# A change to a kernel

A Trainium2 kernel in raw Bass. Each change is traced through the code before it is run; then its result is given, and at the end why.

## The inputs

From the reference program:

~~~python
D_MODEL = 1024
BATCH = 1
SEQ = 256
DEPTH = 1
HEAD_DIM = 64
DIL_GROUPS = ((128, 1), (512, 4), (2048, 16))
N_DIL_GROUPS = 3
DIL_HEADS = 4
MOBA_HEADS = 8
MOBA_BLOCK = 256
MOBA_TOPK = 3
MOBA_Q_CHUNK = 16
N_SELF_HEADS = N_DIL_GROUPS * DIL_HEADS + MOBA_HEADS
REL_BUCKETS = 32
REL_MAX_DIST = 2048
N_MEM = 256
CROSS_HEADS = 4
CROSS_HEAD_DIM = 128
PEER_HEADS = 8
PEER_N_KEYS = 128
PEER_N_EXPERTS = PEER_N_KEYS * PEER_N_KEYS
PEER_KEY_DIM = 256
PEER_TOPK = 16
PEER_TOKEN_CHUNK = 128
RMS_EPS = 1e-6
NEG_INF = -1e30
DIL_WIDTH = N_DIL_GROUPS * 3 * DIL_HEADS * HEAD_DIM
MOBA_WIDTH = 3 * MOBA_HEADS * HEAD_DIM
GATE_WIDTH = 2 * D_MODEL
IN_COLS = DIL_WIDTH + MOBA_WIDTH + GATE_WIDTH
kernel_name = 'hybrid_dilated_moba_peer_layer'
_drawn_inputs = setup_inputs
def setup_inputs(seed: int = 0) -> dict:
    key = jax.random.key(seed)
    ks = jax.random.split(key, 20)
    f32 = jnp.float32
    D = D_MODEL
    def nrm(k, shape, scale):
        return jax.random.normal(k, shape, f32) * scale
    def gain(k, shape):
        return 1.0 + 0.05 * jax.random.normal(k, shape, f32)
    wa = DIL_HEADS * HEAD_DIM
    wb = MOBA_HEADS * HEAD_DIM
    wc = CROSS_HEADS * CROSS_HEAD_DIM
    return {
        'x': nrm(ks[0], (BATCH, SEQ, D), 1.0),
        'mem': nrm(ks[1], (BATCH, N_MEM, D), 1.0),
        'rel_bias': nrm(ks[2], (REL_BUCKETS, N_SELF_HEADS), 0.5),
        'g_mix': gain(ks[3], (DEPTH, D)),
        'w_in': nrm(ks[4], (DEPTH, D, IN_COLS), D ** -0.5),
        'b_gate': nrm(ks[5], (DEPTH, GATE_WIDTH), 0.02),
        'w_branch_a': nrm(ks[6], (DEPTH, wa, D), wa ** -0.5),
        'w_branch_b': nrm(ks[7], (DEPTH, wb, D), wb ** -0.5),
        'w_out': nrm(ks[8], (DEPTH, D, D), D ** -0.5),
        'g_cross': gain(ks[9], (DEPTH, D)),
        'g_mem': gain(ks[10], (DEPTH, D)),
        'w_q_cross': nrm(ks[11], (DEPTH, D, wc), D ** -0.5),
        'w_kv_cross': nrm(ks[12], (DEPTH, D, 2 * wc), D ** -0.5),
        'w_o_cross': nrm(ks[13], (DEPTH, wc, D), wc ** -0.5),
        'g_ffn': gain(ks[14], (DEPTH, D)),
        'w_q_peer': nrm(ks[15], (DEPTH, D, PEER_HEADS * PEER_KEY_DIM), D ** -0.5),
        'peer_sub_keys': nrm(ks[16], (DEPTH, 2, PEER_N_KEYS, PEER_KEY_DIM // 2), (PEER_KEY_DIM // 2) ** -0.5),
        'peer_u': nrm(ks[17], (DEPTH, PEER_N_EXPERTS, D), D ** -0.5),
        'peer_v': nrm(ks[18], (DEPTH, PEER_N_EXPERTS, D), 0.5),
        'g_final': gain(ks[19], (D,)),
    }
def setup_inputs(seed=0):
    import zlib
    import numpy as np
    out = dict(_drawn_inputs(seed))
    spreads = {}
    factors = {'b_gate': 5.849, 'g_cross': 2.932}
    for name, (base, spread) in spreads.items():
        noise = np.random.default_rng([zlib.crc32(name.encode()), seed]).standard_normal(out[name].shape)
        drawn = base * np.exp(spread * noise) if base else spread * noise
        out[name] = jnp.asarray(drawn.astype(out[name].dtype))
    for name, factor in factors.items():
        out[name] = (out[name] * factor).astype(out[name].dtype)
    return out
~~~

## The kernel

This version passes the check below. Parts that the changes do not touch are left out, as marked.

~~~python
from contextlib import ExitStack
import numpy as np
import concourse.bass as bass
from concourse import mybir
ALU = mybir.AluOpType
ACT = mybir.ActivationFunctionType
AX = mybir.AxisListType
F32 = mybir.dt.float32
F32R = mybir.dt.float32r
U32 = mybir.dt.uint32
P = 128
D = 1024
S = 256
TILES = S // P
CHUNKS = D // P
# ... lines 16 to 18 left out
SELF_HEADS = DIL_HEADS * DIL_GROUPS + MOBA_HEADS
SOFTMAXES = DIL_HEADS + MOBA_HEADS
CROSS_HEADS, CROSS_DIM = 4, 128
PEER_HEADS, PEER_KEYS, TOPK = 8, 128, 16
# ... lines 23 to 27 left out
PAIRS = sum(n * w for _, n, w in PAIR_ROWS)
PANEL = 2048
PANELS = ([f"qkv{j}" for j in range(15)] + [f"gate{j}" for j in range(8)]
          + ["branch_a", "branch_b0", "branch_b1", "kv0", "kv1"] + [f"out{j}" for j in range(4)] + ["kv2", "kv3"]
          + [f"qcross{j}" for j in range(2)] + [f"ocross{j}" for j in range(2)]
          + [f"qpeer{j}" for j in range(PEER_HEADS)])
RAW_RING = 2
SPLIT_RING = 3
RING = 8
GROUP = 2
# ... lines 38 to 43 stand in the diff
        return [g * DIL_HEADS + r for g in range(DIL_GROUPS)]
    return [DIL_HEADS * DIL_GROUPS + r - DIL_HEADS]
def self_slots(r):
# ... lines 47 to 52 stand in the diff
        order.append((name, engine))
    for c in range(4):
        add(f"turn_mix{c}", "both")
    add("line", "dve")
    add("keys", "act")
    for j in range(15):
        add(f"qkv{j}", "act")
# ... lines 60 to 78 stand in the diff
        add(f"out{j}", "dve")
    add("kv2", "act")
    add("kv3", "act")
    for c in range(4):
        add(f"turn_cross{c}", "both")
    for j in range(2):
        add(f"qcross{j}", "act")
    for h in range(CROSS_HEADS):
        add(f"cross_score{h}", "act")
    for h in range(CROSS_HEADS + 1):
        if h < CROSS_HEADS:
# ... lines 90 to 97 stand in the diff
    for h in range(PEER_HEADS + 1):
        if h < PEER_HEADS:
            add(f"qpeer{h}", "act")
        if h >= 1:
            add(f"key_score{h - 1}", "act")
    return order
PRODUCTS = product_order()
PLACE = {name: n for n, (name, _) in enumerate(PRODUCTS)}
TAKER = {name: "dve" if e == "both" else e for name, e in PRODUCTS}
def taken_count(name):
    return sum(1 for other, _ in PRODUCTS[:PLACE[name] + 1] if TAKER[other] == TAKER[name])
def high_count(name):
    return sum(1 for _, e in PRODUCTS[:PLACE[name] + 1] if e == "both")
def last_product_of_panel(panel):
    return {"branch_a": "branchA3", "branch_b0": "branchB1", "branch_b1": "branchB3",
            "ocross0": "ocross0_1", "ocross1": "ocross1_1"}.get(panel, panel)
def build(nc, x_in, mem_in, rel_bias, panels, keys_in, experts, gain_cols, gain_rows, ident_in,
          onehot_in, mask_in, iota_in, out):
    with ExitStack() as ctx:
        def sb(name, shape, dt=F32):
            return ctx.enter_context(nc.sbuf_tensor(name, shape, dt))
        def sem(name):
            return ctx.enter_context(nc.semaphore(name))
        line_dram = nc.dram_tensor("line_scratch", [P, SELF_HEADS, LINE_PAD], F32)
        x = sb("x", [P, TILES, D])
        raw = sb("raw", [P, RAW_RING, PANEL])
        w_hi = sb("w_hi", [P, SPLIT_RING, PANEL], F32R)
        w_lo = sb("w_lo", [P, SPLIT_RING, PANEL], F32R)
        h_hi = sb("h_hi", [P, CHUNKS, S], F32R)
        h_lo = sb("h_lo", [P, CHUNKS, S], F32R)
        o_hi = sb("o_hi", [P, CHUNKS, S], F32R)
        o_lo = sb("o_lo", [P, CHUNKS, S], F32R)
        ident = sb("ident", [P, P])
        gains = sb("gains", [P, 48])
        half_b = sb("half_b", [P, 16])
        iota = sb("iota", [P, PAIRS])
        keysT = sb("keysT", [P, 2, PEER_KEYS])
        qpT = sb("qpT", [P, 2, 2, S])
        work = sb("work", [P, TOPK * PAIRS])
        neg_max = sb("neg_max", [P, SOFTMAXES, TILES])
        row_max = sb("row_max", [P, SOFTMAXES, TILES])
        row_sum = sb("row_sum", [P, SOFTMAXES, TILES])
# ... lines 140 to 143 left out
        c_inv = sb("c_inv", [P, CROSS_HEADS, TILES])
        sumsq = sb("sumsq", [P, 5, TILES])
# ... lines 146 to 151 stand in the diff
        ranked_i = sb("ranked_i", [P, 2, TOPK], U32)
        pairs = sb("pairs", [P, 2, PAIRS])
# ... lines 154 to 163 left out
        gate = sb("gate", [P, TOPK])
# ... lines 165 to 179 left out
        bias = part(7680, SELF_HEADS, S)
        probs = part(12800, SELF_HEADS, 384)
        gates = part(0, 2 * CHUNKS, S)
        probsT = part(7680, 8, 384)
        mix_xn = part(16896, TILES, D)
# ... lines 185 to 189 left out
        mem_rows = part(20480, TILES, D)
        qcT = part(0, CROSS_HEADS, S)
        c_probs = part(1024, CROSS_HEADS, TILES * S)
        c_probsT = part(3072, 2, TILES * S)
        cross_xn = part(5120, TILES, D)
# ... lines 195 to 201 stand in the diff
        h_rows = part(20480, TILES, D)
        g_ffn_row = part(11264, D)
# ... lines 204 to 209 stand in the diff
        panel_in = [sem(f"panel_in{i}") for i in range(RAW_RING)]
        w_hi_ready = sem("w_hi_ready")
        w_lo_ready = sem("w_lo_ready")
# ... lines 213 to 217 left out
        product_ready = sem("product_ready")
        taken = {"act": sem("taken_act"), "dve": sem("taken_dve")}
        sumsq_ready = sem("sumsq_ready")
# ... lines 221 to 224 left out
        half_b_ready = sem("half_b_ready")
# ... lines 226 to 232 left out
        merged_sum = sem("merged_sum")
        merged_hi = sem("merged_hi")
        merged_ready = sem("merged_ready")
# ... lines 236 to 252 left out
        out_done = sem("out_done")
        def bank(name):
# ... lines 255 to 261 stand in the diff
        block = ctx.enter_context(nc.Block())
        @block.sync
        def _(sp):
            def load_panel(n):
                if n >= RAW_RING:
                    sp.wait_ge(w_lo_ready, n - RAW_RING + 1)
# ... lines 268 to 283 stand in the diff
                load_panel(n)
                if name == "qkv4":
                    sp.wait_ge(taken["dve"], taken_count("line"))
                    sp.dma_start(line_dram.ap().rearrange("q h c -> h q c"),
                                 line[0:SELF_HEADS].unsqueeze(1).to_broadcast([SELF_HEADS, P, LINE_PAD])
                                 ).then_inc(line_out, 16)
                if name == "qkv7":
                    sp.wait_ge(line_out, 16)
                    sp.dma_start(bias, bass.AP(line_dram, P - 1, [[SELF_HEADS * LINE_PAD - 1, P],
# ... lines 293 to 299 stand in the diff
            for t in range(TILES):
                sp.wait_ge(final_ready, t + 1)
                sp.dma_start(out[0, t * P:(t + 1) * P, :], x[:, t, :]).then_inc(out_done, 16)
            sp.wait_ge(out_done, 16 * TILES)
        @block.tensor
        def _(pe):
            def begin(name):
                n = PLACE[name]
                if n >= BANKS:
                    before = PRODUCTS[n - BANKS][0]
                    pe.wait_ge(taken[TAKER[before]], taken_count(before))
                return bank(name)
            def panel(name):
                n = PANELS.index(name)
                pe.wait_ge(w_lo_ready, n + 1)
                return w_hi[:, n % SPLIT_RING, :], w_lo[:, n % SPLIT_RING, :]
# ... lines 316 to 321 left out
            def turn(stage, xn):
                pe.wait_ge(xn_ready, NORM[stage] + 1)
                for c in range(4):
                    b = begin(f"turn_{stage}{c}")
                    for k in range(2):
                        for t in range(TILES):
                            mm = pe.transpose(b[:, k * S + t * P:k * S + (t + 1) * P],
                                              xn[:, t, (2 * c + k) * P:(2 * c + k + 1) * P], ident[:])
                    mm.then_inc(product_ready, 1)
            def channels_by_tokens(name, acts_t):
                w = panel(name)
                b = begin(name)
                for blk in range(2):
                    for k in range(CHUNKS):
                        at = k * S + blk * P
                        mm = split_product(b[:, blk * S:(blk + 1) * S], cut(w, slice(None), slice(at, at + P)),
                                           cut(acts_t, slice(None), k, slice(None)), k == 0, k == CHUNKS - 1)
                mm.then_inc(product_ready, 1)
            def tokens_by_channels(name, acts_t):
                w = panel(name)
                b = begin(name)
                for t in range(TILES):
                    for k in range(CHUNKS):
                        mm = split_product(b[:, t * S:(t + 1) * S],
                                           cut(acts_t, slice(None), k, slice(t * P, (t + 1) * P)),
                                           cut(w, slice(None), slice(k * S, (k + 1) * S)), k == 0, k == CHUNKS - 1)
                mm.then_inc(product_ready, 1)
            def all_taken(name):
                for e in ("act", "dve"):
                    count = sum(1 for other, _ in PRODUCTS[:PLACE[name] + 1] if TAKER[other] == e)
                    if count:
# ... lines 353 to 360 stand in the diff
                      start=True, stop=True).then_inc(product_ready, 1)
            b = begin("keys")
            for p in range(2):
                mm = pe.transpose(b[:, p * P:(p + 1) * P], keys_rows[:, p, :], ident[:])
            mm.then_inc(product_ready, 1)
            all_taken("turn_mix3")
            for j in range(15):
                if j in VALUE_PANELS:
                    tokens_by_channels(f"qkv{j}", h)
                else:
                    channels_by_tokens(f"qkv{j}", h)
            all_taken("qkv14")
            for r in range(SOFTMAXES):
                for s, head in zip(self_slots(r), self_softmax_heads(r)):
                    b = begin(f"score{s}")
                    lo = HEAD_DIM * (head % 2)
                    q = qT[lo:lo + HEAD_DIM, head // 2, :]
# ... lines 378 to 385 stand in the diff
                    for s in self_slots(r):
                        b = begin(f"probs_t{s}")
# ... lines 388 to 393 stand in the diff
                    lo = HEAD_DIM * ((r - 1) % 2)
                    heads = self_softmax_heads(r - 1)
                    for i, head in enumerate(heads):
                        pt = probsT[:, self_slots(r - 1)[i] % 8, :]
                        v = vv[:, :, head * HEAD_DIM:(head + 1) * HEAD_DIM]
                        pe.matmul(b[lo:lo + HEAD_DIM, 0:S], v[:, 0, :], pt[:, 0:S], start=(i == 0), stop=False)
# ... lines 400 to 405 stand in the diff
                    w = panel("branch_a" if branch == "A" else f"branch_b{c // 2}")
                    width = PANEL // chunks
                    b = begin(f"branch{branch}{c}")
                    for i in range(2):
                        col = (2 * c + i) * P % width
                        for k in range(chunks):
                            at = k * width + col
                            mm = split_product(b[:, i * S:(i + 1) * S], cut(w, slice(None), slice(at, at + P)),
# ... lines 414 to 428 stand in the diff
                channels_by_tokens(f"qcross{j}", h)
            all_taken("qcross1")
            for n in range(CROSS_HEADS):
# ... lines 432 to 435 left out
                mm.then_inc(product_ready, 1)
            for n in range(CROSS_HEADS + 1):
                if n < CROSS_HEADS:
                    b = begin(f"cross_probs_t{n}")
                    pe.wait_ge(c_probs_ready, n + 1)
                    for m in range(TILES):
                        for t in range(TILES):
                            mm = pe.transpose(b[:, m * S + t * P:m * S + (t + 1) * P],
                                              c_probs[:, n, t * S + m * P:t * S + (m + 1) * P], ident[:])
                    mm.then_inc(product_ready, 1)
                if n >= 1:
                    b = begin(f"cross_o{n - 1}")
                    all_taken(f"cross_probs_t{n - 1}")
                    for m in range(TILES):
                        mm = pe.matmul(b[:, 0:S], cV[:, m, (n - 1) * P:n * P],
                                       c_probsT[:, (n - 1) % 2, m * S:(m + 1) * S],
# ... lines 452 to 460 stand in the diff
                                           cut(w, slice(None), slice(k * 512, (k + 1) * 512)),
                                           k == 0, k == CROSS_HEADS - 1)
                    mm.then_inc(product_ready, 1)
            turn("ffn", ffn_xn)
            all_taken("turn_ffn3")
            def use_group(u, t, g):
                pe.wait_ge(diag_ready, u * (TOPK // GROUP) + (g + 1))
                for s in range(g * GROUP, (g + 1) * GROUP):
                    for half in range(2):
                        at = D + half * 512
                        mm = pe.matmul(y[:, t, half * 512:(half + 1) * 512], diag[:, s % DIAGS, :],
                                       ring[:, s % RING, at:at + 512], start=False, stop=False,
                                       skip_group_check=True)
                    mm.then_inc(slot_free, 1)
            for n in range(PEER_HEADS + 1):
# ... lines 476 to 484 left out
                if n >= 1:
                    b = begin(f"key_score{n - 1}")
                    all_taken(f"qpeer{n - 1}")
                    for t in range(TILES):
                        for p in range(2):
                            mm = pe.matmul(b[:, (2 * t + p) * P:(2 * t + p + 1) * P],
                                           qpT[:, (n - 1) % 2, p, t * P:(t + 1) * P], keysT[:, p, :],
                                           start=True, stop=True)
                    mm.then_inc(product_ready, 1)
                for g in FIRST_UNIT[n]:
                    use_group(0, 0, g)
            with pe.Fori(1, PEER_HEADS) as u:
                for g in range(TOPK // GROUP):
                    use_group(u, 0, g)
            with pe.Fori(PEER_HEADS, UNITS) as u:
                for g in range(TOPK // GROUP):
                    use_group(u, 1, g)
# ... lines 502 to 515 stand in the diff
            def took(instruction):
                instruction.then_inc(taken["act"], 1)
            def squares(stage, rows):
                n = NORM[stage]
                for t in range(TILES):
                    if stage == "mix":
                        act.wait_ge(x_loaded[t], 16)
                    nc.scalar.activation(y[:, t, :], rows[:, t, :], ACT.Square,
                                         accum_out=sumsq[:, n, t:t + 1]).then_inc(sumsq_ready, 1)
            def roots(stage):
# ... lines 526 to 531 stand in the diff
                    for k in range(2):
                        i = nc.scalar.activation(dst[:, 2 * c + k, :], b[:, k * S:(k + 1) * S], ACT.Copy,
                                                 scale=gains[:, gain + 2 * c + k:gain + 2 * c + k + 1])
# ... lines 535 to 545 stand in the diff
                pace(f"qkv{j}")
# ... lines 547 to 552 stand in the diff
                for t in range(TILES):
                    pr = probs[:, s0:s0 + n, t * P:t * P + (t + 1) * P]
# ... lines 555 to 587 stand in the diff
            squares("cross", x)
            roots("cross")
            for j in range(2, 4):
                pace(f"kv{j}")
                b = take(f"kv{j}")
                took(copy_kv(nc.scalar.copy, j, b, ckT, cV))
            turned("cross", h_hi, 2 * CHUNKS)
            for j in range(2):
                pace(f"qcross{j}")
                b = take(f"qcross{j}")
                took(nc.scalar.copy(qcT[:, 2 * j:2 * j + 2, :].rearrange("p a b -> p (a b)"), b))
            for h in range(CROSS_HEADS):
                b = take(f"cross_score{h}")
                act.wait_ge(c_neg_ready, h + 1)
                for t in range(TILES):
                    i = nc.scalar.activation(c_probs[:, h, t * S:(t + 1) * S], b[:, t * S:(t + 1) * S], ACT.Exp,
# ... lines 604 to 616 stand in the diff
                act.wait_ge(top_ready, n)
                nc.scalar.activation(top_exp[:], top[:], ACT.Exp, bias=neg_top[:, 0:1],
                                     accum_out=top_sum[:, 0:1]).then_inc(top_exp_ready, 1)
# ... lines 620 to 623 left out
            by_unit = scores.rearrange("p (t h k) -> p t h k", t=TILES, h=PEER_HEADS)
            for h in range(PEER_HEADS + 1):
                if h < PEER_HEADS:
                    pace(f"qpeer{h}")
                    b = take(f"qpeer{h}")
# ... lines 629 to 642 left out
            def final_squares(t):
                nc.scalar.activation(x[:, t, :], y[:, t, :], ACT.Square,
                                     accum_out=sumsq[:, NORM["final"], t:t + 1]).then_inc(sumsq_ready, 1)
                act.wait_ge(meansq_ready, NORM["final"] + t + 1)
                nc.scalar.activation(root[:, NORM["final"], t:t + 1], meansq[:, NORM["final"], t:t + 1],
                                     ACT.Sqrt).then_inc(root_ready, 1)
            act.wait_ge(slot_free, RING + PEER_HEADS * TOPK)
# ... lines 650 to 655 left out
        def _(dve):
            def take(name):
                dve.wait_ge(product_ready, PLACE[name] + 1)
                return bank(name)
# ... lines 660 to 673 stand in the diff
                nc.vector.tensor_scalar(meansq[:, n, :], sumsq[:, n, :], 1.0 / D, EPS, ALU.mult, ALU.add
                                        ).then_inc(meansq_ready, 1)
# ... lines 676 to 678 left out
            def normalise(stage, rows, xn):
                inverse_roots(stage)
                for t in range(TILES):
                    i = nc.vector.tensor_scalar(xn[:, t, :], rows[:, t, :], rstd[:, NORM[stage], t:t + 1], None,
                                                ALU.mult)
                i.then_inc(xn_ready, 1)
            def turned(stage, hi, lo, gain):
                for c in range(4):
                    b = take(f"turn_{stage}{c}")
                    dve.wait_ge(high_ready, high_count(f"turn_{stage}{c}"))
                    for k in range(2):
                        n = 2 * c + k
                        i = nc.vector.scalar_tensor_tensor(lo[:, n, :], b[:, k * S:(k + 1) * S],
                                                           gains[:, gain + n:gain + n + 1],
# ... lines 693 to 707 stand in the diff
                dve.wait_ge(row_inv_ready, r + 1)
                s0, n = self_slots(r)[0], len(self_slots(r))
                for t in range(TILES):
                    pr = probs[:, s0:s0 + n, t * P:t * P + (t + 1) * P]
                    i = nc.vector.tensor_scalar(pr, pr, row_inv[:, r, t:t + 1], None, ALU.mult)
                i.then_inc(probs_ready, 1)
            dve.wait_ge(bias_in, 16)
            for r in range(SOFTMAXES):
                s0, n = self_slots(r)[0], len(self_slots(r))
                for s, head in zip(self_slots(r), self_softmax_heads(r)):
                    b = take(f"score{s}")
                    nc.vector.scalar_tensor_tensor(probs[:, s, 0:P], b[:, 0:P], HEAD_DIM ** -0.5,
                                                   bias[:, head, P:S], ALU.mult, ALU.add)
                    took(nc.vector.scalar_tensor_tensor(probs[:, s, P:3 * P], b[:, P:3 * P], HEAD_DIM ** -0.5,
                                                        bias[:, head, :], ALU.mult, ALU.add))
                dve.wait_ge(taken["dve"], taken_count(f"score{s}"))
# ... lines 724 to 726 left out
                i.then_inc(row_max_ready, 1)
# ... lines 728 to 774 stand in the diff
                pace(f"out{j}")
                b = take(f"out{j}")
                xs = x[:, :, j * S:(j + 1) * S]
                took(nc.vector.tensor_tensor(xs, xs, b.rearrange("p (t c) -> p t c", t=TILES), ALU.add))
            normalise("cross", x, cross_xn)
            pace("kv2")
            pace("kv3")
            turned("cross", h_hi, h_lo, 2 * CHUNKS)
            pace("qcross0")
            pace("qcross1")
            for h in range(CROSS_HEADS):
                b = take(f"cross_score{h}")
# ... lines 787 to 791 left out
            for h in range(CROSS_HEADS + 2):
                if h < CROSS_HEADS:
                    dve.wait_ge(taken["act"], taken_count(f"cross_score{h}"))
                    nc.vector.reciprocal(c_inv[:, h, :], c_sum[:, h, :]).then_inc(c_inv_ready, 1)
                    dve.wait_ge(c_inv_ready, h + 1)
                    for t in range(TILES):
                        pr = c_probs[:, h, t * S:(t + 1) * S]
                        i = nc.vector.tensor_scalar(pr, pr, c_inv[:, h, t:t + 1], None, ALU.mult)
                    i.then_inc(c_probs_ready, 1)
                if 1 <= h <= CROSS_HEADS:
                    b = take(f"cross_probs_t{h - 1}")
                    if h >= 3:
                        dve.wait_ge(product_ready, PLACE[f"cross_o{h - 3}"] + 1)
                    took(nc.vector.tensor_copy(c_probsT[:, (h - 1) % 2, :], b))
                if h >= 2:
                    b = take(f"cross_o{h - 2}")
# ... lines 808 to 816 stand in the diff
            normalise("ffn", x, ffn_xn)
            turned("ffn", h_hi, h_lo, 3 * CHUNKS)
            dve.wait_ge(rows_in, 16)
            dve.wait_ge(xn_ready, NORM["ffn"] + 1)
            for t in range(TILES):
                i = nc.vector.tensor_tensor(h_rows[:, t, :], ffn_xn[:, t, :], g_ffn_row, ALU.mult)
            i.then_inc(h_rows_ready, 1)
            STEPS = 14
            def route(u, first_head_scores=None):
# ... lines 826 to 831 left out
                if first_head_scores is not None:
                    dve.wait_ge(taken["act"], first_head_scores)
# ... lines 834 to 847 left out
                at = 0
# ... lines 849 to 871 left out
            def gate_weights(u):
# ... lines 873 to 875 left out
                nc.vector.tensor_scalar(gate[:], top_exp[:], top_inv[:, 0:1], None, ALU.mult).then_inc(gate_step, 1)
# ... lines 877 to 898 left out
            for h in range(PEER_HEADS + 1):
                if h < PEER_HEADS:
                    pace(f"qpeer{h}")
                if h == FIRST_SOFTMAX:
# ... lines 903 to 914 stand in the diff
                use_unit(u, 0)
            with dve.Fori(PEER_HEADS, UNITS - 1) as u:
                gate_weights(u)
                route(u + 1)
                use_unit(u, 1)
            def finish(t):
                n = NORM["final"]
                dve.wait_ge(sumsq_ready, TILES * n + t + 1)
                nc.vector.tensor_scalar(meansq[:, n, t:t + 1], sumsq[:, n, t:t + 1], 1.0 / D, EPS, ALU.mult, ALU.add
# ... lines 924 to 927 left out
                nc.vector.scalar_tensor_tensor(x[:, t, :], y[:, t, :], rstd[:, n, t:t + 1], g_final_row,
                                               ALU.mult, ALU.mult).then_inc(final_ready, 1)
# ... lines 930 to 934 left out
        @block.gpsimd
# ... lines 936 to 943 stand in the diff
                    wait_apart(pool, slot_free, u * TOPK + (s + 1))
# ... lines 945 to 952 left out
def copy_kv(copy, j, b, ckT, cV):
    if j < 2:
        return copy(ckT[:, 2 * j:2 * j + 2, :].rearrange("p a b -> p (a b)"), b)
# ... lines 956 to 981 left out
    for at in range(LINE):
# ... lines 983 to 992 left out
    return np.eye(P, dtype=np.float32), onehot, mask, iota
# ... lines 994 to 996 left out
def kernel(**inputs):
# ... lines 998 to 1001 left out
    kv = column_panels(a["w_kv_cross"][0])
# ... lines 1003 to 1008 left out
    gain_cols = np.concatenate([a[g].reshape(-1, P).T for g in ("g_mem", "g_mix", "g_cross", "g_ffn", "b_gate")], axis=1)
    ident, onehot, mask, iota = shape_constants()
# ... lines 1011 to 1025 left out
~~~

## The check

Each version is built for the chip and then run in the instruction-level simulator with its race detector on. The run must end, and the outputs must be finite and agree with the reference within bounds. A version can fail by a data race, a semaphore race, a deadlock, NaN or inf, wrong values, a read of memory that it has not written, or a refusal by the build. The simulator fills memory that was never written with NaN and refuses most reads of bytes that still belong to an earlier tile.

## Change 1, to the kernel above

~~~diff
--- before.py
+++ after.py
@@ -38,6 +38,7 @@
 DIAGS = 4
 FIRST_UNIT = [[], [], [], [0], [1], [2], [3], [4], [5, 6, 7]]
 FIRST_SOFTMAX = 1
+SECOND_ROUTE = 5
 BANKS = 4
 def self_softmax_heads(r):
     if r < DIL_HEADS:
@@ -47,6 +48,8 @@
     if r < DIL_HEADS:
         return [r * DIL_GROUPS + g for g in range(DIL_GROUPS)]
     return [DIL_HEADS * DIL_GROUPS + r - DIL_HEADS]
+GATE_AFTER_SCORES = {3: 0, 7: 1}
+GATE_AFTER_TURN = {1: 2, 3: 3, 5: 4, 7: 5, 9: 6, 11: 7}
 def product_order():
     order = []
     def add(name, engine):
@@ -60,19 +63,21 @@
     for r in range(SOFTMAXES):
         for s in self_slots(r):
             add(f"score{s}", "dve")
-    for j in range(8):
-        add(f"gate{j}", "act")
+        if r in GATE_AFTER_SCORES:
+            add(f"gate{GATE_AFTER_SCORES[r]}", "act")
     for r in range(SOFTMAXES + 1):
         if r < SOFTMAXES:
             for s in self_slots(r):
                 add(f"probs_t{s}", ("act", "dve")[s % 2])
+        if r in GATE_AFTER_TURN:
+            add(f"gate{GATE_AFTER_TURN[r]}", "act")
         if r >= 1:
             add(f"self_o{r - 1}", "both")
+    for c in range(4):
+        add(f"turn_mem{c}", "both")
     for branch in "AB":
         for c in range(4):
             add(f"branch{branch}{c}", "dve")
-    for c in range(4):
-        add(f"turn_mem{c}", "both")
     add("kv0", "act")
     add("kv1", "act")
     for j in range(4):
@@ -90,8 +95,8 @@
             add(f"cross_probs_t{h}", "dve")
         if h >= 1:
             add(f"cross_o{h - 1}", "both")
-    for j in range(2):
-        for t in range(TILES):
+    for t in range(TILES):
+        for j in range(2):
             add(f"ocross{j}_{t}", "dve")
     for c in range(4):
         add(f"turn_ffn{c}", "both")
@@ -146,6 +151,7 @@
         meansq = sb("meansq", [P, 5, TILES])
         root = sb("root", [P, 5, TILES])
         rstd = sb("rstd", [P, 5, TILES])
+        spare = sb("spare", [P, 1])
         key_cur = sb("key_cur", [P, 2, PEER_KEYS])
         key_rest = sb("key_rest", [P, 2, PEER_KEYS])
         ranked = sb("ranked", [P, 2, 2, TOPK])
@@ -195,7 +201,6 @@
         ffn_xn = part(7168, TILES, D)
         ckT = part(9216, CROSS_HEADS, S)
         cV = part(10240, TILES, CROSS_HEADS * CROSS_DIM)
-        merged = work[:, 0:3 * S].rearrange("p (n c) -> p n c", n=3)
         pick = work[:].rearrange("p (k c) -> p k c", k=TOPK)
         ring = part(0, RING, 2 * D)
         scores = arena[:, 16384:16384 + TILES * PEER_HEADS * 2 * PEER_KEYS]
@@ -204,6 +209,7 @@
         g_final_row = raw[:, (len(PANELS) - 2) % RAW_RING, 0:D]
         ps = ctx.enter_context(nc.psum_tensor("ps", [P, BANKS, 512], F32))
         y = ctx.enter_context(nc.psum_tensor("y", [P, TILES, D], F32))
+        first_in = sem("first_in")
         small_in = sem("small_in")
         x_loaded = [sem(f"x_loaded{t}") for t in range(TILES)]
         mem_loaded = sem("mem_loaded")
@@ -255,7 +261,13 @@
             return ps[:, PLACE[name] % BANKS, :]
         NORM = {"mix": 0, "mem": 1, "cross": 2, "ffn": 3, "final": 4}
         UNITS = TILES * PEER_HEADS
-        SMALL = 7
+        SMALL = 5
+        def gate_pair(j):
+            if j in GATE_AFTER_SCORES.values():
+                return qpT[:, j, :, :]
+            return gates[:, 2 * j:2 * j + 2, :]
+        def merged(c):
+            return gates[:, c:c + 2, :]
         def wait_apart(eng, semaphore, value):
             eng.wait_ge(semaphore, value)
             eng.nop(nofuse=True)
@@ -268,16 +280,16 @@
                 sp.dma_start(raw[:, n % RAW_RING, :], panels[n]).then_inc(panel_in[n % RAW_RING], 16)
             for t in range(TILES):
                 sp.dma_start(x[:, t, :], x_in[0, t * P:(t + 1) * P, :]).then_inc(x_loaded[t], 16)
+            sp.dma_start(ident[:], ident_in).then_inc(first_in, 16)
+            sp.dma_start(gains[:], gain_cols).then_inc(first_in, 16)
             load_panel(0)
-            sp.dma_start(ident[:], ident_in).then_inc(small_in, 16)
-            sp.dma_start(gains[:], gain_cols).then_inc(small_in, 16)
             load_panel(1)
-            sp.dma_start(mem_rows, mem_in.rearrange("b (t p) d -> p (b t) d", p=P)).then_inc(mem_loaded, 16)
             sp.dma_start(iota[:], iota_in).then_inc(small_in, 16)
             sp.dma_start(rel_sb[0:rel_bias.shape[0]], rel_bias).then_inc(small_in, 16)
             sp.dma_start(onehot[0:rel_bias.shape[0]], onehot_in).then_inc(small_in, 16)
             sp.dma_start(line_mask[0:SELF_HEADS], mask_in).then_inc(small_in, 16)
             sp.dma_start(keys_rows, keys_in.rearrange("p k c -> k p c")).then_inc(small_in, 16)
+            sp.dma_start(mem_rows, mem_in.rearrange("b (t p) d -> p (b t) d", p=P)).then_inc(mem_loaded, 16)
             for n, name in enumerate(PANELS):
                 if n < RAW_RING:
                     continue
@@ -293,7 +305,7 @@
                                                                   [LINE_PAD, SELF_HEADS], [1, S]])
                                  ).then_inc(bias_in, 16)
                 if name == "qcross0":
-                    sp.wait_ge(merged_ready, CHUNKS)
+                    sp.wait_ge(merged_ready, CHUNKS // 2)
                     sp.dma_start(g_ffn_row, gain_rows[0:1].to_broadcast([P, D])).then_inc(rows_in, 16)
             sp.wait_ge(w_lo_ready, len(PANELS) - 1)
             sp.dma_start(g_final_row, gain_rows[1:2].to_broadcast([P, D])).then_inc(final_row_in, 16)
@@ -353,8 +365,9 @@
                         pe.wait_ge(taken[e], count)
             h = (h_hi, h_lo)
             o = (o_hi, o_lo)
+            pe.wait_ge(first_in, 32)
+            turn("mix", mix_xn)
             pe.wait_ge(small_in, 16 * SMALL)
-            turn("mix", mix_xn)
             nb = rel_bias.shape[0]
             b = begin("line")
             pe.matmul(b[0:SELF_HEADS, 0:LINE_PAD], rel_sb[0:nb], onehot[0:nb],
@@ -378,8 +391,8 @@
                     k = kT[lo:lo + HEAD_DIM, head // 2, :]
                     pe.matmul(b[:, 0:P], q[:, 0:P], k[:, 0:P], start=True, stop=True)
                     pe.matmul(b[:, P:3 * P], q[:, P:S], k, start=True, stop=True).then_inc(product_ready, 1)
-            for j in range(8):
-                channels_by_tokens(f"gate{j}", h)
+                if r in GATE_AFTER_SCORES:
+                    channels_by_tokens(f"gate{GATE_AFTER_SCORES[r]}", h)
             for r in range(SOFTMAXES + 1):
                 if r < SOFTMAXES:
                     pe.wait_ge(probs_ready, r + 1)
@@ -388,6 +401,8 @@
                         for i in range(3):
                             mm = pe.transpose(b[:, i * P:(i + 1) * P], probs[:, s, i * P:(i + 1) * P], ident[:])
                         mm.then_inc(product_ready, 1)
+                if r in GATE_AFTER_TURN:
+                    channels_by_tokens(f"gate{GATE_AFTER_TURN[r]}", h)
                 if r >= 1:
                     b = begin(f"self_o{r - 1}")
                     all_taken(f"probs_t{self_slots(r - 1)[-1]}")
@@ -400,6 +415,7 @@
                         mm = pe.matmul(b[lo:lo + HEAD_DIM, P:S], v[:, 1, :], pt[:, S:3 * P],
                                        start=False, stop=(i == len(heads) - 1))
                     mm.then_inc(product_ready, 1)
+            turn("mem", mem_rows)
             all_taken(f"self_o{SOFTMAXES - 1}")
             for branch, first_chunk, chunks in (("A", 0, 2), ("B", 2, 4)):
                 for c in range(4):
@@ -414,15 +430,14 @@
                                                cut(o, slice(None), first_chunk + k, slice(None)),
                                                k == 0, k == chunks - 1)
                     mm.then_inc(product_ready, 1)
-            turn("mem", mem_rows)
             all_taken("turn_mem3")
             for j in range(2):
-                channels_by_tokens(f"kv{j}", o)
-            pe.wait_ge(merged_ready, CHUNKS)
+                channels_by_tokens(f"kv{j}", h)
+            pe.wait_ge(merged_ready, CHUNKS // 2)
             for j in range(4):
-                tokens_by_channels(f"out{j}", h)
+                tokens_by_channels(f"out{j}", o)
             for j in range(2, 4):
-                tokens_by_channels(f"kv{j}", o)
+                tokens_by_channels(f"kv{j}", h)
             turn("cross", cross_xn)
             all_taken("turn_cross3")
             for j in range(2):
@@ -452,9 +467,9 @@
                                        start=(m == 0), stop=(m == TILES - 1))
                     mm.then_inc(product_ready, 1)
             all_taken(f"cross_o{CROSS_HEADS - 1}")
-            for j in range(2):
-                w = panel(f"ocross{j}")
-                for t in range(TILES):
+            for t in range(TILES):
+                for j in range(2):
+                    w = panel(f"ocross{j}")
                     b = begin(f"ocross{j}_{t}")
                     for k in range(CROSS_HEADS):
                         mm = split_product(b, cut(o, slice(None), k, slice(t * P, (t + 1) * P)),
@@ -502,14 +517,15 @@
         @block.scalar
         def _(act):
             split = [0]
+            def split_panel(n):
+                act.wait_ge(panel_in[n % RAW_RING], 16 * (n // RAW_RING + 1))
+                if n >= SPLIT_RING:
+                    act.wait_ge(product_ready, PLACE[last_product_of_panel(PANELS[n - SPLIT_RING])] + 1)
+                nc.scalar.copy(w_hi[:, n % SPLIT_RING, :], raw[:, n % RAW_RING, :]).then_inc(w_hi_ready, 1)
+                split[0] += 1
             def pace(name):
                 while split[0] <= min(PANELS.index(name) + 2, len(PANELS) - 1):
-                    n = split[0]
-                    act.wait_ge(panel_in[n % RAW_RING], 16 * (n // RAW_RING + 1))
-                    if n >= SPLIT_RING:
-                        act.wait_ge(product_ready, PLACE[last_product_of_panel(PANELS[n - SPLIT_RING])] + 1)
-                    nc.scalar.copy(w_hi[:, n % SPLIT_RING, :], raw[:, n % RAW_RING, :]).then_inc(w_hi_ready, 1)
-                    split[0] += 1
+                    split_panel(split[0])
             def take(name):
                 act.wait_ge(product_ready, PLACE[name] + 1)
                 return bank(name)
@@ -526,6 +542,8 @@
                 n = NORM[stage]
                 act.wait_ge(meansq_ready, n + 1)
                 nc.scalar.activation(root[:, n, :], meansq[:, n, :], ACT.Sqrt).then_inc(root_ready, 1)
+            def load_sqrt_table():
+                nc.scalar.activation(spare[:, 0:1], row_sum[:, 0, 0:1], ACT.Sqrt)
             def turned(stage, dst, gain):
                 for c in range(4):
                     b = take(f"turn_{stage}{c}")
@@ -535,11 +553,13 @@
                     i.then_inc(high_ready, 1)
             squares("mix", x)
             roots("mix")
+            act.wait_ge(first_in, 32)
+            split_panel(0)
+            turned("mix", h_hi, CHUNKS)
+            split_panel(1)
             act.wait_ge(mem_loaded, 16)
             squares("mem", mem_rows)
             roots("mem")
-            act.wait_ge(small_in, 16 * SMALL)
-            turned("mix", h_hi, CHUNKS)
             b = take("keys")
             took(nc.scalar.copy(keysT[:].rearrange("p a b -> p (a b)"), b[:, 0:2 * P]))
             for j in range(15):
@@ -547,6 +567,14 @@
                 b = take(f"qkv{j}")
                 took(copy_qkv(nc.scalar.copy, j, b, qT, kT, vv))
             act.wait_ge(half_b_ready, 1)
+            def take_gate(j):
+                pace(f"gate{j}")
+                b = take(f"gate{j}")
+                for k in range(2):
+                    at = 2 * j + k
+                    i = nc.scalar.activation(gate_pair(j)[:, k, :], b[:, k * S:(k + 1) * S], ACT.Tanh,
+                                             bias=half_b[:, at:at + 1], scale=0.5)
+                took(i)
             for r in range(SOFTMAXES):
                 s0, n = self_slots(r)[0], len(self_slots(r))
                 act.wait_ge(neg_max_ready, r + 1)
@@ -555,33 +583,32 @@
                     i = nc.scalar.activation(pr, pr, ACT.Exp, bias=neg_max[:, r, t:t + 1],
                                              accum_out=row_sum[:, r, t:t + 1])
                 i.then_inc(exp_ready, 1)
-            for j in range(8):
-                pace(f"gate{j}")
-                b = take(f"gate{j}")
-                for k in range(2):
-                    i = nc.scalar.activation(gates[:, 2 * j + k, :], b[:, k * S:(k + 1) * S], ACT.Tanh,
-                                             bias=half_b[:, 2 * j + k:2 * j + k + 1], scale=0.5)
-                took(i)
-            pace("branch_a")
+                if r in GATE_AFTER_SCORES:
+                    take_gate(GATE_AFTER_SCORES[r])
             for r in range(SOFTMAXES + 1):
                 if r < SOFTMAXES:
                     for s in self_slots(r):
                         if TAKER[f"probs_t{s}"] == "act":
                             b = take(f"probs_t{s}")
                             took(nc.scalar.copy(probsT[:, s % 8, :], b[:, 0:384]))
+                if r in GATE_AFTER_TURN:
+                    take_gate(GATE_AFTER_TURN[r])
                 if r >= 1:
                     b = take(f"self_o{r - 1}")
                     self_o_high(nc.scalar.copy, r - 1, b, o_hi).then_inc(high_ready, 1)
+            turned("mem", h_hi, 0)
+            pace("branch_a")
             pace("branch_b0")
             pace("branch_b1")
-            for c in range(CHUNKS):
-                act.wait_ge(merged_sum, c + 1)
-                nc.scalar.copy(h_hi[:, c, :], merged[:, c % 3, :]).then_inc(merged_hi, 1)
-            turned("mem", o_hi, 0)
+            act.wait_ge(product_ready, PLACE["branchB3"] + 1)
+            for c in range(0, CHUNKS, 2):
+                act.wait_ge(merged_sum, c // 2 + 1)
+                nc.scalar.copy(o_hi[:, c:c + 2, :], merged(c)).then_inc(merged_hi, 1)
             for j in range(2):
                 pace(f"kv{j}")
                 b = take(f"kv{j}")
                 took(copy_kv(nc.scalar.copy, j, b, ckT, cV))
+            load_sqrt_table()
             for j in range(4):
                 pace(f"out{j}")
             act.wait_ge(taken["dve"], taken_count("out3"))
@@ -604,13 +631,16 @@
                                              bias=c_neg[:, h, t:t + 1], scale=CROSS_DIM ** -0.5,
                                              accum_out=c_sum[:, h, t:t + 1])
                 took(i)
+            load_sqrt_table()
             for h in range(CROSS_HEADS):
                 b = take(f"cross_o{h}")
                 nc.scalar.copy(o_hi[:, h, :], b[:, 0:S]).then_inc(high_ready, 1)
             for j in range(2):
                 pace(f"ocross{j}")
-            act.wait_ge(taken["dve"], taken_count("ocross1_1"))
-            squares("ffn", x)
+            for t in range(TILES):
+                act.wait_ge(taken["dve"], taken_count(f"ocross1_{t}"))
+                nc.scalar.activation(y[:, t, :], x[:, t, :], ACT.Square,
+                                     accum_out=sumsq[:, NORM["ffn"], t:t + 1]).then_inc(sumsq_ready, 1)
             roots("ffn")
             turned("ffn", h_hi, 3 * CHUNKS)
             def expert_softmax(n):
@@ -660,14 +690,15 @@
             def took(instruction):
                 instruction.then_inc(taken["dve"], 1)
             split = [0]
+            def split_panel(n):
+                dve.wait_ge(w_hi_ready, n + 1)
+                nc.vector.tensor_tensor(w_lo[:, n % SPLIT_RING, :], raw[:, n % RAW_RING, :],
+                                        w_hi[:, n % SPLIT_RING, :].bitcast(F32), ALU.subtract
+                                        ).then_inc(w_lo_ready, 1)
+                split[0] += 1
             def pace(name):
                 while split[0] <= min(PANELS.index(name) + 2, len(PANELS) - 1):
-                    n = split[0]
-                    dve.wait_ge(w_hi_ready, n + 1)
-                    nc.vector.tensor_tensor(w_lo[:, n % SPLIT_RING, :], raw[:, n % RAW_RING, :],
-                                            w_hi[:, n % SPLIT_RING, :].bitcast(F32), ALU.subtract
-                                            ).then_inc(w_lo_ready, 1)
-                    split[0] += 1
+                    split_panel(split[0])
             def inverse_roots(stage):
                 n = NORM[stage]
                 dve.wait_ge(sumsq_ready, TILES * (n + 1))
@@ -693,15 +724,18 @@
                                                            hi[:, n, :].bitcast(F32), ALU.mult, ALU.subtract)
                     took(i)
             normalise("mix", x, mix_xn)
-            normalise("mem", mem_rows, mem_rows)
+            dve.wait_ge(first_in, 32)
+            nc.vector.tensor_scalar(half_b[:], gains[:, 32:48], 0.5, None, ALU.mult).then_inc(half_b_ready, 1)
+            split_panel(0)
+            turned("mix", h_hi, h_lo, CHUNKS)
             dve.wait_ge(small_in, 16 * SMALL)
-            nc.vector.tensor_scalar(half_b[:], gains[:, 32:48], 0.5, None, ALU.mult).then_inc(half_b_ready, 1)
-            turned("mix", h_hi, h_lo, CHUNKS)
             b = take("line")
             took(nc.vector.tensor_tensor(line[0:SELF_HEADS], b[0:SELF_HEADS, 0:LINE_PAD], line_mask[0:SELF_HEADS],
                                          ALU.add))
             for j in range(15):
                 pace(f"qkv{j}")
+                if j == 1:
+                    normalise("mem", mem_rows, mem_rows)
             def self_inverse(r):
                 dve.wait_ge(exp_ready, r + 1)
                 nc.vector.reciprocal(row_inv[:, r, :], row_sum[:, r, :]).then_inc(row_inv_ready, 1)
@@ -728,47 +762,38 @@
                 dve.wait_ge(row_max_ready, r + 1)
                 nc.vector.tensor_scalar(neg_max[:, r, :], row_max[:, r, :], -1.0, None, ALU.mult
                                         ).then_inc(neg_max_ready, 1)
+                if r in GATE_AFTER_SCORES:
+                    pace(f"gate{GATE_AFTER_SCORES[r]}")
                 if r >= 2:
                     self_inverse(r - 2)
             self_inverse(SOFTMAXES - 2)
             self_inverse(SOFTMAXES - 1)
-            for j in range(8):
-                pace(f"gate{j}")
-            pace("branch_a")
             for r in range(SOFTMAXES + 1):
                 if r < SOFTMAXES:
                     for s in self_slots(r):
                         if TAKER[f"probs_t{s}"] == "dve":
                             b = take(f"probs_t{s}")
                             took(nc.vector.tensor_copy(probsT[:, s % 8, :], b[:, 0:384]))
+                if r in GATE_AFTER_TURN:
+                    pace(f"gate{GATE_AFTER_TURN[r]}")
                 if r >= 1:
                     b = take(f"self_o{r - 1}")
                     dve.wait_ge(high_ready, high_count(f"self_o{r - 1}"))
                     took(self_o_low(nc.vector.tensor_tensor, r - 1, b, o_hi, o_lo))
+            turned("mem", h_hi, h_lo, 0)
+            pace("branch_a")
             dve.wait_ge(gates_ready, 8)
             for c in range(4):
                 b = take(f"branchA{c}")
-                g = gates[:, 2 * c:2 * c + 2, :].rearrange("p a b -> p (a b)")
-                took(nc.vector.tensor_tensor(g, g, b, ALU.mult))
+                g = gate_pair(c).rearrange("p a b -> p (a b)")
+                took(nc.vector.tensor_tensor(merged(2 * c).rearrange("p a b -> p (a b)"), g, b, ALU.mult))
             pace("branch_b0")
-            def merge_low(c):
-                dve.wait_ge(merged_hi, c + 1)
-                nc.vector.tensor_tensor(h_lo[:, c, :], merged[:, c % 3, :], h_hi[:, c, :].bitcast(F32),
-                                        ALU.subtract).then_inc(merged_ready, 1)
             for c in range(4):
                 b = take(f"branchB{c}")
                 g = gates[:, CHUNKS + 2 * c:CHUNKS + 2 * c + 2, :].rearrange("p a b -> p (a b)")
                 took(nc.vector.tensor_tensor(g, g, b, ALU.mult))
-                dve.wait_ge(taken["dve"], taken_count(f"branchB{c}"))
-                for n in (2 * c, 2 * c + 1):
-                    nc.vector.tensor_tensor(merged[:, n % 3, :], gates[:, n, :], gates[:, CHUNKS + n, :], ALU.add
-                                            ).then_inc(merged_sum, 1)
-                    if n >= 1:
-                        merge_low(n - 1)
                 if c == 1:
                     pace("branch_b1")
-            merge_low(CHUNKS - 1)
-            turned("mem", o_hi, o_lo, 0)
             pace("kv0")
             pace("kv1")
             for j in range(4):
@@ -808,9 +833,10 @@
                     dve.wait_ge(high_ready, high_count(f"cross_o{h - 2}"))
                     took(nc.vector.tensor_tensor(o_lo[:, h - 2, :], b[:, 0:S], o_hi[:, h - 2, :].bitcast(F32),
                                                  ALU.subtract))
-            for j in range(2):
-                pace(f"ocross{j}")
-                for t in range(TILES):
+            pace("ocross0")
+            pace("ocross1")
+            for t in range(TILES):
+                for j in range(2):
                     b = take(f"ocross{j}_{t}")
                     xs = x[:, t, j * 512:(j + 1) * 512]
                     took(nc.vector.tensor_tensor(xs, xs, b, ALU.add))
@@ -903,12 +929,13 @@
                     steps = route(0, taken_count("key_score0"))
                     assert steps == STEPS
                     gate_weights(0)
-                if h == PEER_HEADS:
-                    route(1, taken_count(f"key_score{PEER_HEADS - 1}"))
+                if h == SECOND_ROUTE:
+                    route(1, taken_count("key_score1"))
                 for g in FIRST_UNIT[h]:
                     for s in range(g * GROUP, (g + 1) * GROUP):
                         dot(0, 0, s)
                     weights_diag(0, g)
+            dve.wait_ge(taken["act"], taken_count(f"key_score{PEER_HEADS - 1}"))
             with dve.Fori(1, PEER_HEADS) as u:
                 gate_weights(u)
                 route(u + 1)
@@ -936,8 +963,18 @@
         def _(pool):
             for j in range(8):
                 pool.wait_ge(taken["act"], taken_count(f"gate{j}"))
-                g = gates[:, 2 * j:2 * j + 2, :]
+                g = gate_pair(j)
                 nc.gpsimd.tensor_scalar(g, g, 0.5, 0.5, ALU.mult, ALU.add).then_inc(gates_ready, 1)
+            for c in range(4):
+                pool.wait_ge(taken["dve"], taken_count(f"branchB{c}"))
+                m = merged(2 * c)
+                nc.gpsimd.tensor_tensor(m, m, gates[:, CHUNKS + 2 * c:CHUNKS + 2 * c + 2, :], ALU.add
+                                        ).then_inc(merged_sum, 1)
+            for c in range(4):
+                pool.wait_ge(merged_hi, c + 1)
+                nc.gpsimd.tensor_tensor(o_lo[:, 2 * c:2 * c + 2, :], merged(2 * c),
+                                        o_hi[:, 2 * c:2 * c + 2, :].bitcast(F32), ALU.subtract
+                                        ).then_inc(merged_ready, 1)
             def gather(u, parity):
                 pool.wait_ge(experts_ready, u + 1)
                 for s in range(TOPK):
~~~

### Trace

1. The diff, in order.
 - Constants: `SECOND_ROUTE`, `GATE_AFTER_SCORES`, `GATE_AFTER_TURN`.
 - `product_order`: gates 0 and 1 move among the scores and gates 2 to 7 among the turns. `turn_mem` moves ahead of the branches, and `ocross` becomes t-major.
 - Buffers: `spare` is added and `merged` leaves `work`. `gate_pair` puts pairs 0 and 1 in `qpT`, and `merged(c)` lies in `gates`.
 - Semaphores: `first_in` is added, `SMALL` goes from 7 to 5, and the `merged_ready` target goes from 8 to 4.
 - Sync: the loads of `ident`, `gains` and `mem_rows` are reordered.
 - PE: waits on `first_in`. The gates and `turn("mem")` move, kv reads `h`, out reads `o`, and the ocross loops swap.
 - ACT: `split_panel`, `load_sqrt_table` and `take_gate` appear. The opening becomes split 0, turned mix, split 1, squares and roots of mem. Merged high parts go to `o_hi`, and the ffn squares run per tile.
 - DVE: `half_b` and split 0 come earlier, `normalise("mem")` moves into the qkv loop at `j == 1`, and the merge code is removed. `route(1)` comes earlier.
 - Pool: performs the merge add and writes `o_lo`.

2. Loads. Five loads increment `small_in` (iota, rel_bias, onehot, mask, keys), giving 80 = 16 * 5. Two increment `first_in`, giving 32. Each waiter asks for the full total, so completion order among the DMAs does not matter. PE waits for 32 before the first transpose, which uses `ident`, and for 80 before `line`. DVE and ACT wait for 32 before they use `gains`. These counts agree.

3. Opening of ACT. `squares("mix", x)` gives `sumsq_ready` 2. `roots("mix")` waits for `meansq_ready` 1. Then come `first_in`, `split_panel(0)` (`w_hi_ready` 1), `turned("mix", ...)` and `split_panel(1)` (`w_hi_ready` 2). After `mem_loaded`, `squares("mem", ...)` gives `sumsq_ready` 4. Then `roots("mem")` runs `act.wait_ge(meansq_ready, n + 1)` with n = 1, so the target is 2. Only after it stand `take("keys")` and `pace("qkv0")`, the first place where ACT splits panel 2.

4. Opening of DVE. `normalise("mix", ...)` increments `meansq_ready` to 1. Then `half_b`, `split_panel(0)` (needs `w_hi_ready` 1), turned mix and `line` follow. Can ACT supply these? Yes: `high_ready` rises to 4 in ACT's turned mix, and `w_hi_ready` 1 precedes it. PE's `line` needs banks whose takers are the mix turns: it is product 4, so it waits for `turn_mix0` to be taken by DVE, which happens. DVE gets past `line`.

5. DVE at j = 0: `pace("qkv0")` runs `while split[0] <= min(0 + 2, ...)` with `split[0]` = 1. Panel 1 waits for `w_hi_ready` 2, which ACT gave. Panel 2 waits `dve.wait_ge(w_hi_ready, 3)`. Who gives the third increment? Only ACT's `split_panel(2)`, inside `pace("qkv0")`, after `roots("mem")`.

6. Who gives `meansq_ready` 2? The increment stands in `inverse_roots`, called by `normalise`, and in `finish`, at the very end. For mem the call is now under `if j == 1:`, which follows both `pace("qkv0")` and `pace("qkv1")`. DVE needs `w_hi_ready` 3 and then 4 before it gets there. ACT needs `meansq_ready` 2 before it gives `w_hi_ready` 3. Each waits for the other.

7. Could another engine or queue reordering break the cycle? The Trainium skill's PSUM page says ScalarE and VectorE queues are strict FIFO, and both waits stand in those engines' own streams, so nothing behind them runs. Could an omitted line raise the count? `meansq_ready` targets elsewhere are n + 1 for each stage and `NORM["final"] + t + 1` = 5 and 6, which fit exactly one increment each for mix, mem, cross and ffn. A spare increment would upset all of those. The old code had `normalise("mem", ...)` directly after mix, ahead of every pace; that position no longer exists. The cycle stands.

8. The rest of the machine at that point: PE does `line` and `keys`, then waits at qkv0 for `w_lo_ready` 1, which is given, and `all_taken("turn_mix3")`, also met. It can compute qkv0 and qkv1 (`w_lo_ready` 2), then stops at `w_lo_ready` 3. Sync has loaded panel 2 after `w_lo_ready` 1 and panel 3 after 2, so the DMA for panel 2 is not what is missing. Pool waits for gate 0.

9. Remaining places, briefly. Gate 0 among the scores: ACT's exp 3 needs `neg_max_ready` 4, issued before DVE's `pace("gate0")`, so that one has no cycle. Gate 0 needs panel 17 split, which needs product `qkv14`, already made. `score19` sits four places after gate1, which ACT takes after exp 7; fed by `neg_max_ready` 8, this too proceeds.

10. `merged(2c)` for c = 0 is `gates[0:2]`, written by DVE from `qpT[:, 0]`; for c = 3 it is `gates[6:8]`, in place. Pool's add waits for `branchB{c}` taken, which on a FIFO engine follows `branchA{c}`. ACT's write of `o_hi` waits for product `branchB3`, so PE's reads of `o` are over, and Pool's `o_lo` follows through `merged_hi`. Four increments match `CHUNKS // 2`. Pool's operands are all SBUF.

11. `turned("mem", h_hi, ...)` overwrites `h` only after the product `turn_mem0`, later on PE than gate7, the last reader of the old `h`. `load_sqrt_table` reads `row_sum[:, 0, 0:1]`, written by the exp of r = 0, and `spare` has no reader. In the t-major ocross order, both panels stay held: `last_product_of_panel` names t = 1 for each.

12. Weighing. Nothing before the qkv loop shows a race, an unwritten read or an illegal operand. The cycle of steps 5 and 6 is met on every schedule, early, before any output exists: ACT stands at `meansq_ready` 2 and DVE at `w_hi_ready` 3. The forecast is a deadlock.

Verdict before the run: it deadlocks (chance of passing: 3 in 100).

### Result

The version deadlocked.

~~~text
DeadlockException: Deadlock detected!
simulate(): machine quiescent with 33 timeline(s) still parked — deadlock:
  core 0 I-293: parked on SemWait { wait: SyncWait { sync_type: semaphore, id: 108, ant_name: Some("w_lo_ready"), wait_mode: sem_ge_imm, wait_value: Some(3), wait_reg: None }, receive_overhead_ns: 12 }
  core 0 I-3079: parked on SemWait { wait: SyncWait { sync_type: semaphore, id: 118, ant_name: Some("meansq_ready"), wait_mode: sem_ge_imm, wait_value: Some(2), wait_reg: None }, receive_overhead_ns: 8 }
  core 0 I-3598: parked on SemWait { wait: SyncWait { sync_type: semaphore, id: 107, ant_name: Some("w_hi_ready"), wait_mode: sem_ge_imm, wait_value: Some(3), wait_reg: None }, receive_overhead_ns: 7 }
[cut]
~~~

## Trying a fix

Steps 5 and 6 found it: `meansq_ready` 2 parks ACT in `roots("mem")`, `w_hi_ready` 3 parks DVE in `pace("qkv0")`, and `w_lo_ready` 3 is PE behind them. ACT's root belongs after `pace("qkv1")`, matching DVE's `j == 1`, so the later normalisation stays.

~~~diff
--- before.py
+++ after.py
@@ -560,9 +560,10 @@
             act.wait_ge(mem_loaded, 16)
             squares("mem", mem_rows)
-            roots("mem")
             b = take("keys")
             took(nc.scalar.copy(keysT[:].rearrange("p a b -> p (a b)"), b[:, 0:2 * P]))
             for j in range(15):
                 pace(f"qkv{j}")
+                if j == 1:
+                    roots("mem")
                 b = take(f"qkv{j}")
                 took(copy_qkv(nc.scalar.copy, j, b, qT, kT, vv))
~~~

ACT now gives `w_hi_ready` 3 and 4 before it waits for `meansq_ready` 2. Panel 3 needs only product `qkv0`, for which `w_lo_ready` 1 suffices. DVE then reaches the mem normalisation, whose `sumsq_ready` 4 precedes the loop. Counts and the order of `root_ready` are unchanged. The remaining risk is a fault that the early deadlock hid, chiefly in the earlier `route(1)`, whose body is left out, or in the moved gates. Chance of passing: 80 in 100.

The patched version passed the check.

The pass confirms that moving `roots("mem")` cures the cycle; the squares stay early, and no chip ran it. ACT's root now waits behind two more splits. Moving DVE's `normalise("mem", ...)` ahead of its qkv loop would also break the cycle (not run), at the cost of that move. The lines of `inverse_roots` after its increment of `meansq_ready` are left out, so what DVE waits for there rests on the pass. One claim needs correcting. "Panel 3 needs only product `qkv0`": it also needs its load, which sync starts at `w_lo_ready` 2.

## Why change 1 failed

The rule comes from the code: a wait blocks all that follows in its own stream, so two streams can each hold back the increment that the other awaits. Before the change, DVE raised the count ahead of its paced loop, with nothing there that needed a later split from ACT. The Trainium skill's page on hangs names unsatisfiable semaphore waits as a cause, so a chip would hang too (not run).

The trace in hindsight. The forecast was right, and steps 5 and 6 decided it. Step 8's PE stop fits the message too, though sync's `load_panel(4)` waits for the same value. Step 6 places an increment of `meansq_ready` in `finish`; the line that would show it is left out, and the parked wait shows that nothing supplied the missing count. Steps 9 to 11 concern code that the failing run never reached; the patched version keeps those lines, and its simulator pass supports them there only.

To carry over. When one side of a handshake between engines moves past other waits, count what each engine has already given at its wait, and check that the other engine can reach the matching increment with no more than that from it.
